# A change to a kernel

A Trainium2 kernel in Tile. Each change is traced through the code before it is run; then its result is given, and at the end why.

## The inputs

From the reference program:

~~~python
D_MODEL = 2048
BATCH = 1
SEQ = 512
DEPTH = 2
GRID_W = 64
CTX_LEN = 256
HEAD_DIM = 128
Q_BLOCK = 128
ROPE_BASE = 10000.0
EPS = 1e-6
NEG_INF = -1e30
A_HEADS = 8
A_QK_DIM = 64
A_V_DIM = 128
B_HEADS = 8
B_KV_HEADS = 2
WINDOW = 128
NBAND = (WINDOW + Q_BLOCK - 1) // Q_BLOCK
PAD = NBAND * Q_BLOCK
BAND = (2 * NBAND + 1) * Q_BLOCK
C_HEADS = 8
C_KV_HEADS = 2
D_HEADS = 8
D_Q_RANK = 512
D_KV_RANK = 256
D_NOPE = 128
D_ROPE = 64
D_V = 128
A_Q = A_HEADS * 2 * A_QK_DIM
A_K = A_HEADS * 2 * A_QK_DIM
A_V = A_HEADS * A_V_DIM
A_IN = A_Q + A_K + A_V
B_Q = B_HEADS * HEAD_DIM
B_K = B_KV_HEADS * HEAD_DIM
B_V = B_KV_HEADS * HEAD_DIM
B_IN = B_Q + B_K + B_V
C_Q = C_HEADS * HEAD_DIM
C_K = C_KV_HEADS * HEAD_DIM
C_V = C_KV_HEADS * HEAD_DIM
C_IN = C_Q + C_K + C_V
D_IN = D_Q_RANK + D_KV_RANK + D_ROPE
MIX_WIDTH = A_HEADS * A_V_DIM + B_HEADS * HEAD_DIM
EVEN_IN = A_IN + B_IN + MIX_WIDTH
ODD_IN = C_IN + D_IN + MIX_WIDTH
N_EVEN = (DEPTH + 1) // 2
N_ODD = DEPTH // 2
def setup_inputs(seed: int = 0) -> dict:
    key = jax.random.key(seed)
    ks = jax.random.split(key, 23)
    n = lambda k, shape, s: jax.random.normal(k, shape, jnp.float32) * s
    gain = lambda k, shape: 1.0 + 0.02 * jax.random.normal(k, shape, jnp.float32)
    return {
        "x": n(ks[0], (BATCH, SEQ, D_MODEL), 1.0),
        "c": n(ks[1], (BATCH, D_MODEL), 1.0),
        "ctx": n(ks[2], (BATCH, CTX_LEN, D_MODEL), 1.0),
        "c_ctx": n(ks[3], (D_MODEL,), 1.0),
        "w_mod": n(ks[4], (DEPTH, D_MODEL, 3 * D_MODEL), 0.5 * D_MODEL ** -0.5),
        "b_mod": n(ks[5], (DEPTH, 3 * D_MODEL), 0.01),
        "norm_g": gain(ks[6], (DEPTH, D_MODEL)),
        "w_o": n(ks[7], (DEPTH, MIX_WIDTH, D_MODEL), MIX_WIDTH ** -0.5),
        "final_g": gain(ks[8], (D_MODEL,)),
        "e_w_in": n(ks[9], (N_EVEN, D_MODEL, EVEN_IN), D_MODEL ** -0.5),
        "a_lam_q1": n(ks[10], (N_EVEN, A_QK_DIM), 0.1),
        "a_lam_k1": n(ks[11], (N_EVEN, A_QK_DIM), 0.1),
        "a_lam_q2": n(ks[12], (N_EVEN, A_QK_DIM), 0.1),
        "a_lam_k2": n(ks[13], (N_EVEN, A_QK_DIM), 0.1),
        "a_sub_g": gain(ks[14], (N_EVEN, A_V_DIM)),
        "b_sink": n(ks[15], (N_EVEN, B_HEADS), 1.0),
        "o_w_in": n(ks[16], (N_ODD, D_MODEL, ODD_IN), D_MODEL ** -0.5),
        "c_q_g": gain(ks[17], (N_ODD, HEAD_DIM)),
        "c_k_g": gain(ks[18], (N_ODD, HEAD_DIM)),
        "d_q_a_g": gain(ks[19], (N_ODD, D_Q_RANK)),
        "d_kv_a_g": gain(ks[20], (N_ODD, D_KV_RANK)),
        "d_w_q_b": n(ks[21], (N_ODD, D_Q_RANK, D_HEADS * (D_NOPE + D_ROPE)), D_Q_RANK ** -0.5),
        "d_w_kv_b": n(ks[22], (N_ODD, D_KV_RANK, D_HEADS * (D_NOPE + D_V)), D_KV_RANK ** -0.5),
    }
def setup_inputs(seed=0):
    import zlib
    import numpy as np
    out = dict(_drawn_inputs(seed))
    spreads = {}
    factors = {'b_mod': 8.0,
     'norm_g': 8.0,
     'final_g': 23.87,
     'a_lam_q1': 8.0,
     'a_lam_k1': 3.508,
     'a_lam_q2': 200.0,
     'a_lam_k2': 3.92,
     'a_sub_g': 8.0,
     'b_sink': 8.0,
     'c_q_g': 8.0,
     'c_k_g': 8.0,
     'd_q_a_g': 8.0,
     'd_kv_a_g': 8.0,
     'd_w_q_b': 5.155}
    for name, (base, spread) in spreads.items():
        noise = np.random.default_rng([zlib.crc32(name.encode()), seed]).standard_normal(out[name].shape)
        drawn = base * np.exp(spread * noise) if base else spread * noise
        out[name] = __import__('jax').numpy.asarray(drawn.astype(out[name].dtype))
    for name, factor in factors.items():
        out[name] = (out[name] * factor).astype(out[name].dtype)
    return out
~~~

## The kernel

This version passes the check below. Parts that the changes do not touch are left out, as marked.

~~~python
from contextlib import ExitStack
import numpy as np
import concourse.bass as bass
import concourse.tile as tile
from concourse import mybir
from concourse._compat import with_exitstack
F32 = mybir.dt.float32
F32R = mybir.dt.float32r
AF = mybir.ActivationFunctionType
ALU = mybir.AluOpType
AX = mybir.AxisListType
PSUM = bass.MemoryType.PSUM
DRAM = bass.MemoryType.DRAM
P = 128
D_MODEL = 2048
NCH = D_MODEL // P
SEQ = 512
CTX = 256
TOK = SEQ + CTX
EPS = 1e-6
NEG = -1e30
GRID_W = 64
A_Q0, A_K0, A_V0 = 0, 1024, 2048
B_Q0, B_K0, B_V0 = 3072, 4096, 4352
E_G0 = 4608
C_Q0, C_K0, C_V0 = 0, 1024, 1280
D_CQ0, D_CKV0, D_KPE0 = 1536, 2048, 2304
O_G0 = 2368
LAM_INIT = 0.2
V_C, V_CC, V_NG, V_SUB, V_CQ, V_CK, V_QA, V_KVA, V_FG = 0, 16, 32, 64, 65, 66, 67, 71, 73
NV1 = 89
@with_exitstack
def trunk_kernel(ctx: ExitStack, tc: tile.TileContext, T):
    nc = tc.nc
    out = T["out"]
    const = ctx.enter_context(tc.tile_pool(name="const", bufs=1))
    hp = ctx.enter_context(tc.tile_pool(name="hp", bufs=32))
# ... lines 38 to 57 stand in the diff
        return hp.tile([P, TOK], dt, tag="hT", name=name)
    x0d = [dr.tile([P, TOK], F32, name=f"x0d{j}") for j in range(NCH)]
# ... lines 60 to 92 stand in the diff
    sth = const.tile([P, 32], F32, name="sth")
    nc.scalar.activation(sth, vcol[:, 0:32], AF.Tanh, scale=0.5)
    nc.vector.tensor_scalar(sth, sth, 1.0, 0.5, op0=ALU.add, op1=ALU.mult)
    for v in range(2):
        nc.vector.tensor_tensor(
            sil[:, :, v:v + 1].rearrange("p a b -> p (a b)"),
            sth[:, 16 * v:16 * v + 16], vcol[:, 16 * v:16 * v + 16], op=ALU.mult)
    ones = const.tile([P, P], F32, name="ones")
    nc.vector.memset(ones, 1.0)
    epsc = const.tile([P, 1], F32, name="epsc")
    nc.vector.memset(epsc, EPS)
# ... lines 104 to 134 stand in the diff
    def ascale(l, k, v):
        return modc[l][:, NCH + k, v:v + 1]
# ... lines 137 to 142 stand in the diff
    def sub(o, a, h):
        nc.vector.tensor_tensor(o, a, h.bitcast(F32), op=ALU.subtract)
    def rstd_rows(acc, n, dim, pool_tile):
# ... lines 146 to 170 stand in the diff
                    nc.tensor.transpose(out=tp[:, 128 * (t - t0):128 * (t - t0) + 128],
                                        in_=xt[t][:, 128 * i:128 * i + 128], identity=ident)
                if t0 == 0:
# ... lines 174 to 180 stand in the diff
                sq = tmp("sq")
                nc.scalar.square(sq, xk)
# ... lines 183 to 189 stand in the diff
                                    op0=ALU.mult, op1=ALU.add)
        h = hslot(f"h{l}_{k}")
        lo = hslot(f"l{l}_{k}")
# ... lines 193 to 268 stand in the diff
        nc.scalar.copy(qa[0:64, :n], r[0:64, :n])
        nc.scalar.copy(qb[64:128, :n], r[64:128, :n])
        sub(qa[64:128, :n], r[0:64, :n], qa[0:64, :n])
        sub(qb[0:64, :n], r[64:128, :n], qb[64:128, :n])
        return qa, qb
    def k_stacks(r, mk):
        ka, kb, kh = mk("ka"), mk("kb"), mk("kh")
# ... lines 276 to 281 left out
    def split(r, n, mk, name):
        h, lo = mk(name + "h"), mk(name + "l")
        nc.scalar.copy(h[:, :n], r[:, :n])
        sub(lo[:, :n], r[:, :n], h[:, :n])
        return h, lo
    def v_tokens(pl, pc, mk):
        ev = tmp("ev")
        nc.scalar.copy(ev[:, :512], pl)
# ... lines 290 to 296 stand in the diff
            sub(vl[:, c0:c1], tp[:, :c1 - c0], vh[:, c0:c1])
        return vh, vl
    def silu2(pl, pc, mk):
        sg = mk("sg")
        for ps, c0, c1 in ((pl, 0, 512), (pc, 512, 768)):
            if ps is None:
                continue
            th = tmp("th")
            nc.scalar.activation(th[:, :c1 - c0], ps, AF.Tanh, scale=0.5)
            nc.vector.scalar_tensor_tensor(sg[:, c0:c1], th[:, :c1 - c0], 1.0, ps, op0=ALU.add, op1=ALU.mult)
        return sg
    def scores(passes, lo, hi, masks=()):
        S = pss.tile([P, 1024], F32, name="S")
        c0 = 512 - 128 * (hi - lo)
# ... lines 311 to 322 left out
    def softmax(S, c0, scale, sink=None):
# ... lines 324 to 348 left out
            tp = pst.tile([P, 512], F32, name="T")
# ... lines 350 to 368 left out
    for i, nme in enumerate(("a_lam_q1", "a_lam_k1", "a_lam_q2", "a_lam_k2")):
# ... lines 370 to 375 left out
    for i in range(2):
        nc.vector.tensor_tensor(lamr[:, 2 * i, :], lamr[:, 2 * i, :], lamr[:, 2 * i + 1, :], op=ALU.mult)
        nc.vector.reduce_sum(lam2[:, i:i + 1], lamr[:, 2 * i, :], axis=AX.X)
    nc.scalar.activation(lam2, lam2, AF.Exp)
    nlam = const.tile([P, 1], F32, name="nlam")
# ... lines 381 to 389 stand in the diff
                pt = p_tiles()
                for u, t in enumerate(pr):
                    c = slice(128 * t, 128 * t + 128)
                    lo, hi = (0, 4) if t < 4 else (4, 4)
                    S, c0 = scores([(qa[0:64, c], kh[0:64]), (qa[:, c], ka)], lo, hi)
                    e1, r1 = softmax(S, c0, 0.125)
                    S, c0 = scores([(qb[64:128, c], kh[64:128]), (qb[:, c], kb)], lo, hi)
                    e2, r2 = softmax(S, c0, 0.125)
                    nc.vector.tensor_tensor(r2, r2, nlam, op=ALU.mult)
                    nc.vector.tensor_scalar(e2[:, c0:768], e2[:, c0:768], r2, None, op0=ALU.mult)
                    nc.vector.scalar_tensor_tensor(e1[:, c0:768], e1[:, c0:768], r1, e2[:, c0:768],
# ... lines 401 to 415 stand in the diff
        nc.sync.dma_start(yd[l][j][:, :n], t_all[:, :n])
# ... lines 417 to 440 stand in the diff
                masks = ([(t - 1, 0)] if t > 0 else []) + ([(t + 1, 1)] if t < 3 else [])
            else:
                lo, hi, masks = 4, 4, []
            pt = p_tiles()
            for u, h in enumerate(pr):
                S, c0 = scores(passes3(*qs[u], kh, kl, t), lo, hi, masks)
# ... lines 447 to 449 left out
            O = pso.tile([P, 512], F32, name="O")
# ... lines 451 to 454 left out
    for g in range(2):
        r = roped(*proj(w, B_K0 + 128 * g), 128)
        kh, kl = split(r, TOK, slotr, "k")
        tick()
        vh, vl = v_tokens(*proj(w, B_V0 + 128 * g), slotr)
        tick()
        for p2 in range(2):
            pr = (4 * g + 2 * p2, 4 * g + 2 * p2 + 1)
            qs = []
            for h in pr:
                r = roped(*proj(w, B_Q0 + 128 * h), 128)
                qs.append(split(r, TOK, slotr, "q"))
# ... lines 467 to 483 stand in the diff
        nc.sync.dma_start(res, x0d[j])
        pl, pc = proj(T["w_o"][0], 128 * j, xs=ys)
        nx = slot("nx")
        nc.vector.scalar_tensor_tensor(nx[:, :512], pl, gatec(0, j, 0), res[:, :512], op0=ALU.mult, op1=ALU.add)
# ... lines 488 to 491 left out
        else:
            sq = tmp("sq")
            nc.scalar.square(sq, nx)
            nc.gpsimd.tensor_tensor(acc1, acc1, sq, op=ALU.add)
# ... lines 496 to 502 stand in the diff
        nc.sync.dma_start(xk, x1d[k])
        hT[k] = make_h(1, k, xk, rs1)
    w = T["o_w_in"][0]
    def full_attend(qfn, kfn, vh, vl, scale_of):
        O = pso.tile([P, 512], F32, name="O")
        for pi in range(2):
            pt = p_tiles()
            for u in range(2):
                t = 2 * pi + u
                S, c0 = scores(kfn(t), 0, 4)
                e, rd = softmax(S, c0, scale_of(t))
# ... lines 514 to 522 stand in the diff
        nc.scalar.square(sq[:, :512], pl)
        nc.scalar.square(sq[:, 512:768], pc)
        rs = tmp("rs")
        rstd_rows(sq, TOK, P, rs)
        kn = tmp("ev")
# ... lines 528 to 546 stand in the diff
            qsc = sm.tile([P, 8], F32, name="qsc", bufs=2)
# ... lines 548 to 612 stand in the diff
    def d_pe(p2):
        raw = wp.tile([P, 1024], F32, name="wraw", bufs=3)
        rv = raw[:, :512].rearrange("p (k c) -> p k c", k=4)
# ... lines 616 to 630 stand in the diff
            h = 2 * p2 + u
            pl, _ = proj(wq, 192 * h, xs=cqn, lat_only=True)
            ev = tmp("ev")
            nc.scalar.copy(ev[:, :512], pl)
            qh, ql = split(ev, 512, slotr, "q")
            pl, pc = proj(wkv, 256 * h, xs=kvn)
# ... lines 637 to 643 stand in the diff
                ps = passes3(qh, ql, kh, kl, t)
# ... lines 645 to 655 stand in the diff
    acc2 = fp.tile([P, 512], F32, name="acc2", bufs=1)
    for j in range(NCH):
        res = fp.tile([P, 512], F32, name="res2")
        nc.sync.dma_start(res, x1d[j][:, :512])
        pl, _ = proj(T["w_o"][1], 128 * j, xs=ys, lat_only=True)
        nx = fp.tile([P, 512], F32, name="nx2")
        nc.vector.scalar_tensor_tensor(nx, pl, gatec(1, j, 0), res, op0=ALU.mult, op1=ALU.add)
# ... lines 663 to 669 left out
        nc.vector.tensor_scalar(xg, nx, vcol[:, V_FG + j:V_FG + j + 1], None, op0=ALU.mult)
        tp = pst.tile([P, 512], F32, name="T")
        for t in range(4):
            nc.tensor.transpose(out=tp[:, 128 * t:128 * t + 128], in_=xg[:, 128 * t:128 * t + 128], identity=ident)
# ... lines 674 to 680 stand in the diff
    fr = sm.tile([P, 8], F32, name="fr", bufs=1)
    nc.scalar.activation(fr, mp[:, :8], AF.Sqrt, bias=epsc, scale=1.0 / D_MODEL)
    nc.vector.reciprocal(fr, fr)
    for t in range(4):
        if t % 2:
            nc.scalar.mul(xo[t], xo[t], fr[:, 2 * t:2 * t + 1])
# ... lines 687 to 695 stand in the diff
    inv = (np.float32(10000.0) ** (-np.arange(n, dtype=np.float32) / np.float32(n))).astype(np.float32)
    row = (tok // GRID_W).astype(np.float32)
    col = (tok % GRID_W).astype(np.float32)
    ang = np.concatenate([row[:, None] * inv[None], col[:, None] * inv[None]], axis=-1)
    cos = np.cos(ang).astype(np.float32).T
    sin = np.sin(ang).astype(np.float32).T
# ... lines 702 to 704 left out
def _constants():
    cos64, sin64 = _angles(64)
    cos128, sin128 = _angles(128)
    i = np.arange(P)[:, None]
    j = np.arange(P)[None, :]
    tri = np.concatenate([np.where(j >= i, 0.0, NEG), np.where(j <= i, 0.0, NEG)], axis=1).astype(np.float32)
    sel = np.zeros((P, 2), np.float32)
# ... lines 712 to 733 stand in the diff
~~~

## The check

Each version is built for the chip and then run in the instruction-level simulator with its race detector on. The run must end, and the outputs must be finite and agree with the reference within bounds. A version can fail by a data race, a semaphore race, a deadlock, NaN or inf, wrong values, a read of memory that it has not written, or a refusal by the build. The simulator fills memory that was never written with NaN and refuses most reads of bytes that still belong to an earlier tile. Tile gives a tile its slot at its first write; tiles of one tag take their slots in the order in which the code first writes them, while other ready work may be reordered; a deadlock over slots is found when the kernel is built.

## Change 1, to the kernel above

~~~diff
--- before.py
+++ after.py
@@ -38,20 +38,23 @@
     wp = ctx.enter_context(tc.tile_pool(name="wp", bufs=4))
     sm = ctx.enter_context(tc.tile_pool(name="sm", bufs=6))
     dr = ctx.enter_context(tc.tile_pool(name="dr", bufs=1, space=DRAM))
-    psj = ctx.enter_context(tc.tile_pool(name="psj", bufs=2, space=PSUM))
+    psj = ctx.enter_context(tc.tile_pool(name="psj", bufs=3, space=PSUM))
     pss = ctx.enter_context(tc.tile_pool(name="pss", bufs=1, space=PSUM))
     pst = ctx.enter_context(tc.tile_pool(name="pst", bufs=2, space=PSUM))
     pso = ctx.enter_context(tc.tile_pool(name="pso", bufs=1, space=PSUM))
-    psm = ctx.enter_context(tc.tile_pool(name="psm", bufs=1, space=PSUM))
     att = ExitStack()
     s3 = att.enter_context(tc.tile_pool(name="s3", bufs=10))
-    tm = att.enter_context(tc.tile_pool(name="tm", bufs=4))
+    tm = att.enter_context(tc.tile_pool(name="tm", bufs=3))
     ep = att.enter_context(tc.tile_pool(name="ep", bufs=3))
     pp = att.enter_context(tc.tile_pool(name="pp", bufs=1))
     def slot(name):
         return s3.tile([P, TOK], F32, tag="s3", name=name)
     def slotr(name):
         return s3.tile([P, TOK], F32R, tag="s3", name=name)
+    def oslot(name):
+        return s3.tile([P, TOK], F32, tag="o", name=name, bufs=2)
+    def sgslot(name):
+        return s3.tile([P, TOK], F32, tag="sg", name=name, bufs=2)
     def tmp(name):
         return tm.tile([P, TOK], F32, tag="tmp", name=name)
     def hslot(name, dt=F32R):
@@ -60,33 +63,19 @@
     x1d = [dr.tile([P, TOK], F32, name=f"x1d{j}") for j in range(NCH)]
     yd = [[dr.tile([P, TOK], F32, name=f"yd{l}_{j}") for j in range(NCH)] for l in range(2)]
     sgd = [dr.tile([P, SEQ], F32, name=f"sgd{j}") for j in range(8)]
-    def cload(name, shape):
-        t = const.tile(shape, F32, name=f"c_{name}")
-        nc.sync.dma_start(t, T[name])
-        return t
-    ident = cload("ident", [P, P])
-    vrow1 = tmp("vrow1")
-    vrow2 = tmp("vrow2")
-    def rows(dst, at, ap, n):
-        nc.sync.dma_start(dst[at:at + n, :P], ap)
-    rows(vrow1, V_C, T["c"].rearrange("o (r p) -> (o r) p", p=P), 16)
-    rows(vrow1, V_CC, T["c_ctx"].rearrange("(r p) -> r p", p=P), 16)
-    rows(vrow1, V_NG, T["norm_g"].rearrange("l (r p) -> (l r) p", p=P), 32)
-    rows(vrow1, V_SUB, T["a_sub_g"], 1)
-    rows(vrow1, V_CQ, T["c_q_g"], 1)
-    rows(vrow1, V_CK, T["c_k_g"], 1)
-    rows(vrow1, V_QA, T["d_q_a_g"].rearrange("o (r p) -> (o r) p", p=P), 4)
-    rows(vrow1, V_KVA, T["d_kv_a_g"].rearrange("o (r p) -> (o r) p", p=P), 2)
-    rows(vrow1, V_FG, T["final_g"].rearrange("(r p) -> r p", p=P), 16)
-    rows(vrow2, 0, T["b_mod"].rearrange("l (r p) -> (l r) p", p=P), 96)
-    sel = cload("sel", [P, 2])
+    vrow = tmp("vrow")
+    nc.sync.dma_start(vrow[:, 0:256].rearrange("p (a b) -> p a b", a=2), T["vec"].rearrange("(a p) b -> p a b", p=P))
+    cid = const.tile([P, P + 2], F32, name="cid")
+    nc.sync.dma_start(cid, T["cid"])
+    ident = cid[:, 0:P]
+    sel = cid[:, P:P + 2]
     vcol = const.tile([P, NV1], F32, name="vcol")
     bmod = const.tile([P, 96], F32, name="bmod")
     tp = pst.tile([P, 512], F32, name="T")
-    nc.tensor.transpose(out=tp[:, :NV1], in_=vrow1[:NV1, :P], identity=ident[:NV1, :NV1])
+    nc.tensor.transpose(out=tp[:, :NV1], in_=vrow[:NV1, 0:P], identity=ident[:NV1, :NV1])
     nc.vector.tensor_copy(vcol, tp[:, :NV1])
     tp = pst.tile([P, 512], F32, name="T")
-    nc.tensor.transpose(out=tp[:, :96], in_=vrow2[:96, :P], identity=ident[:96, :96])
+    nc.tensor.transpose(out=tp[:, :96], in_=vrow[:96, P:2 * P], identity=ident[:96, :96])
     nc.vector.tensor_copy(bmod, tp[:, :96])
     sil = const.tile([P, NCH, 32], F32, name="sil")
     nc.vector.memset(sil, 0.0)
@@ -104,31 +93,30 @@
     modc = [const.tile([P, 3 * NCH, 2], F32, name=f"modc{l}") for l in range(2)]
     def mod_block(l, b):
         src = T["w_mod"][l].rearrange("(g r p) c -> p r g c", r=4, p=P)
-        acc = psm.tile([P, 512], F32, name="M")
+        acc = pst.tile([P, 512], F32, name="T")
         for r in range(4):
-            for gp in range(2):
-                raw = wp.tile([P, 1024], F32, name="wraw", bufs=3)
-                rv = raw.rearrange("p (g c) -> p g c", g=2)
-                nc.sync.dma_start(rv, src[:, r, 2 * gp:2 * gp + 2, 512 * b:512 * b + 512])
-                for g in range(2):
-                    j = 2 * gp + g
-                    nc.tensor.matmul(acc[32 * j:32 * j + 32, :], lhsT=sil[:, 4 * j + r, :], rhs=rv[:, g, :],
-                                     start=(r == 0), stop=(r == 3), tile_position=(0, 32 * j))
-        asb = sm.tile([P, 512], F32, name="asb", bufs=1)
-        nc.scalar.copy(asb, acc)
-        mp = psm.tile([P, 512], F32, name="M")
-        for i in range(4):
+            tag, bufs = ("wraw", 3) if not hT and r % 2 else ("mraw", 2)
+            raw = wp.tile([P, 1024], F32, tag=tag, name=tag, bufs=bufs)
+            rv = raw.rearrange("p (g c) -> p g c", g=4)
+            nc.sync.dma_start(rv, src[:, r, :, 256 * b:256 * b + 256])
+            for j in range(4):
+                nc.tensor.matmul(acc[32 * j:32 * j + 32, :256], lhsT=sil[:, 4 * j + r, :], rhs=rv[:, j, :],
+                                 start=(r == 0), stop=(r == 3), tile_position=(0, 32 * j))
+        asb = sm.tile([P, 256], F32, name="asb", bufs=1)
+        nc.scalar.copy(asb, acc[:, :256])
+        mp = pst.tile([P, 512], F32, name="T")
+        for i in range(2):
             nc.tensor.matmul(mp[:, 2 * i:2 * i + 2], lhsT=asb[:, 128 * i:128 * i + 128], rhs=sel,
                              start=True, stop=True)
-        dst = modc[l][:, 4 * b:4 * b + 4, :]
+        dst = modc[l][:, 2 * b:2 * b + 2, :]
         nc.vector.tensor_tensor(
-            dst, mp[:, 0:8].rearrange("p (a b) -> p a b", b=2),
-            bmod[:, 48 * l + 4 * b:48 * l + 4 * b + 4].unsqueeze(2).broadcast_to([P, 4, 2]), op=ALU.add)
-        if 4 <= b < 8:
-            k0 = 4 * (b - 4)
+            dst, mp[:, 0:4].rearrange("p (a b) -> p a b", b=2),
+            bmod[:, 48 * l + 2 * b:48 * l + 2 * b + 2].unsqueeze(2).broadcast_to([P, 2, 2]), op=ALU.add)
+        if 8 <= b < 16:
+            k0 = 2 * (b - 8)
             nc.vector.scalar_tensor_tensor(
                 dst, dst, 1.0,
-                vcol[:, V_NG + 16 * l + k0:V_NG + 16 * l + k0 + 4].unsqueeze(2).broadcast_to([P, 4, 2]),
+                vcol[:, V_NG + 16 * l + k0:V_NG + 16 * l + k0 + 2].unsqueeze(2).broadcast_to([P, 2, 2]),
                 op0=ALU.add, op1=ALU.mult)
     def shift(l, k, v):
         return modc[l][:, k, v:v + 1]
@@ -137,6 +125,7 @@
     def gatec(l, k, v):
         return modc[l][:, 2 * NCH + k, v:v + 1]
     bg = []
+    hT = []
     def background():
         if bg:
             mod_block(*bg.pop(0))
@@ -146,25 +135,61 @@
         for c0, c1 in ((0, 512), (512, n)):
             if c1 <= c0:
                 continue
-            mp = psm.tile([P, 512], F32, name="M")
+            mp = pst.tile([P, 512], F32, name="T")
             nc.tensor.matmul(mp[:, :c1 - c0], lhsT=ones, rhs=acc[:, c0:c1], start=True, stop=True)
             nc.scalar.activation(pool_tile[:, c0:c1], mp[:, :c1 - c0], AF.Sqrt, bias=epsc, scale=1.0 / dim)
         nc.vector.reciprocal(pool_tile[:, :n], pool_tile[:, :n])
+    def wsplit(rv, nk, cols=P):
+        res = []
+        for k0 in range(0, nk, 4):
+            n = min(4, nk - k0)
+            wh = wp.tile([P, 4, P], F32R, name="wh", bufs=4)
+            wl = wp.tile([P, 4, P], F32R, name="wl", bufs=4)
+            for c in range(0, P, cols):
+                nc.scalar.copy(wh[:, :n, c:c + cols], rv[:, k0:k0 + n, :])
+                sub(wl[:, :n, c:c + cols], rv[:, k0:k0 + n, :], wh[:, :n, c:c + cols])
+            res += [(wh[:, i, :], wl[:, i, :]) for i in range(n)]
+        return res
+    def wraw(src, nk, cols=P):
+        raw = wp.tile([P, 1024], F32, name="wraw", bufs=3)
+        rv = raw[:, :nk * cols].rearrange("p (k c) -> p k c", k=nk)
+        nc.sync.dma_start(rv, src.rearrange("(k p) c -> p k c", p=P))
+        return rv
+    def mm_step(lat, cx, wk, xk, first, last):
+        wh, wl = wk
+        xh, xl = xk
+        regs = [(lat, 0, 512)] + ([(cx, 512, 768)] if cx is not None else [])
+        for o, c0, c1 in regs:
+            nc.tensor.matmul(o, lhsT=wh, rhs=xh[:, c0:c1], start=first, stop=False)
+            nc.tensor.matmul(o, lhsT=wh, rhs=xl[:, c0:c1], start=False, stop=False)
+        for o, c0, c1 in regs:
+            nc.tensor.matmul(o, lhsT=wl, rhs=xh[:, c0:c1], start=False, stop=last)
+    def proj(w, col, xs=None, lat_only=False, cols=P):
+        xs = hT if xs is None else xs
+        n = len(xs)
+        lat = psj.tile([P, 512], F32, name="J")
+        cx = None if lat_only else psj.tile([P, 512], F32, name="J")[:, :256]
+        for k0 in range(0, n, 8):
+            nk = min(8, n - k0)
+            ws = wsplit(wraw(w[128 * k0:128 * (k0 + nk), col:col + cols], nk, cols), nk, cols)
+            for i in range(nk):
+                mm_step(lat, cx, ws[i], xs[k0 + i], k0 + i == 0, k0 + i == n - 1)
+        return lat, cx
     def xrows(t, d0):
         if t < 4:
             return T["x"][0, 128 * t:128 * t + 128, d0:d0 + 512]
         return T["ctx"][0, 128 * (t - 4):128 * (t - 4) + 128, d0:d0 + 512]
-    acc = slot("acc")
+    acc = ep.tile([P, TOK], F32, name="e")
     xT = []
     for dg in range(4):
         xt = []
         for t in range(6):
-            a = slot("xin")
+            a = hslot("xin", F32)
             nc.sync.dma_start(a[:, :512], xrows(t, 512 * dg))
             xt.append(a)
         for i in range(4):
             k = 4 * dg + i
-            xk = hslot(f"xT{k}", F32) if k < NCH - 1 else slot("xT")
+            xk = slot("xT") if k < 10 else hslot("xT", F32)
             for t0, t1 in ((0, 4), (4, 6)):
                 tp = pst.tile([P, 512], F32, name="T")
                 for t in range(t0, t1):
@@ -174,7 +199,6 @@
                     nc.vector.tensor_copy(xk[:, 0:512], tp)
                 else:
                     nc.vector.tensor_copy(xk[:, 512:768], tp[:, :256])
-            nc.sync.dma_start(x0d[k], xk)
             if k == 0:
                 nc.scalar.square(acc, xk)
             else:
@@ -183,7 +207,7 @@
                 nc.gpsimd.tensor_tensor(acc, acc, sq, op=ALU.add)
             xT.append(xk)
     def make_h(l, k, xk, rs):
-        xn = xk
+        xn = tmp("xn")
         (nc.gpsimd if k % 3 else nc.vector).tensor_tensor(xn, xk, rs, op=ALU.mult)
         for v, (c0, c1) in enumerate(((0, 512), (512, 768))):
             nc.vector.tensor_scalar(xn[:, c0:c1], xn[:, c0:c1], ascale(l, k, v), shift(l, k, v),
@@ -193,76 +217,65 @@
         nc.scalar.copy(h, xn)
         sub(lo, xn, h)
         return h, lo
-    rs0 = tmp("rs0")
+    rs0 = ep.tile([P, TOK], F32, name="e")
     rstd_rows(acc, TOK, D_MODEL, rs0)
-    hT = [None] * NCH
+    w = T["e_w_in"][0]
+    s_start = pss.tile([P, 1024], F32, name="S")
+    o_start = pso.tile([P, 512], F32, name="O")
+    start_cols = (A_K0, A_Q0, A_V0)
+    start_ps = [(psj.tile([P, 512], F32, name="J"), cx)
+                for cx in (s_start[:, 0:256], s_start[:, 512:768], o_start[:, 0:256])]
+    def mod_group(b):
+        for bb in (2 * b, 2 * b + 1):
+            mod_block(0, 8 + bb)
+            mod_block(0, bb)
+    hs = [None] * NCH
+    mod_group(0)
     for b in range(4):
-        mod_block(0, 4 + b)
-        mod_block(0, b)
-        for i in range(4):
-            hT[4 * b + i] = make_h(0, 4 * b + i, xT[4 * b + i], rs0)
+        if b < 3:
+            mod_group(b + 1)
+        for k in range(4 * b, 4 * b + 4):
+            hs[k] = make_h(0, k, xT[k], rs0)
+            nc.sync.dma_start(x0d[k], xT[k])
+        for (lat, cx), col in zip(start_ps, start_cols):
+            ws = wsplit(wraw(w[512 * b:512 * b + 512, col:col + 128], 4), 4)
+            for i in range(4):
+                k = 4 * b + i
+                mm_step(lat, cx, ws[i], hs[k], k == 0, k == NCH - 1)
     xT = None
-    bg.extend([(0, b) for b in range(8, 12)] + [(1, b) for b in (4, 0, 5, 1, 6, 2, 7, 3, 8, 9, 10, 11)])
-    cos64 = cload("cos64", [P, SEQ])
-    sin64 = cload("sin64", [P, SEQ])
-    cos128 = cload("cos128", [P, SEQ])
-    sin128 = cload("sin128", [P, SEQ])
+    hT.extend(hs)
+    bg.extend([(0, b) for b in range(16, 24)])
+    for b in range(8):
+        bg.extend([(1, 8 + b), (1, b)])
+    bg.extend([(1, b) for b in range(16, 24)])
+    cs = {}
+    def load_cs(dim):
+        for nme in ("cos", "sin"):
+            t = const.tile([P, SEQ], F32, tag=nme, name=f"{nme}{dim}")
+            nc.sync.dma_start(t, T[f"{nme}{dim}"])
+            cs[nme] = t
+    load_cs(64)
     tri = tmp("tri")
     nc.sync.dma_start(tri[:, :2 * P], T["tri"])
     trir = const.tile([P, 2 * P], F32R, name="trir")
     nc.scalar.copy(trir, tri[:, :2 * P])
     identr = const.tile([P, P], F32R, name="identr")
     nc.scalar.copy(identr, ident)
-    def wpiece(src, nk, nc_cols):
-        raw = wp.tile([P, 1024], F32, name="wraw", bufs=3)
-        n = nk * nc_cols
-        rv = raw[:, :n].rearrange("p (k c) -> p k c", k=nk)
-        nc.sync.dma_start(rv, src.rearrange("(k p) c -> p k c", p=P))
-        wh = wp.tile([P, 1024], F32R, name="wh")
-        wl = wp.tile([P, 1024], F32R, name="wl")
-        nc.scalar.copy(wh[:, :n], raw[:, :n])
-        sub(wl[:, :n], raw[:, :n], wh[:, :n])
-        return (wh[:, :n].rearrange("p (k c) -> p k c", k=nk), wl[:, :n].rearrange("p (k c) -> p k c", k=nk))
-    def wcols(w, col, nk=NCH):
-        res = []
-        for k0 in range(0, nk, 8):
-            n = min(8, nk - k0)
-            wh, wl = wpiece(w[128 * k0:128 * (k0 + n), col:col + 128], n, 128)
-            res += [(wh[:, i, :], wl[:, i, :]) for i in range(n)]
-        return res
-    def mm_region(ws, xs, c0, c1):
-        ps = psj.tile([P, 512], F32, name="J")
-        n = len(ws)
-        for k in range(n):
-            wh, wl = ws[k]
-            xh, xl = xs[k]
-            o = ps[:, :c1 - c0]
-            nc.tensor.matmul(o, lhsT=wh, rhs=xh[:, c0:c1], start=(k == 0), stop=False)
-            nc.tensor.matmul(o, lhsT=wh, rhs=xl[:, c0:c1], start=False, stop=False)
-            nc.tensor.matmul(o, lhsT=wl, rhs=xh[:, c0:c1], start=False, stop=(k == n - 1))
-        return ps[:, :c1 - c0]
-    def proj(w, col, xs=None, lat_only=False):
-        xs = hT if xs is None else xs
-        ws = wcols(w, col, len(xs))
-        lat = mm_region(ws, xs, 0, 512)
-        cx = None if lat_only else mm_region(ws, xs, 512, 768)
-        return lat, cx
-    def rope_into(r, ev, dim):
-        cos, sin = (cos64, sin64) if dim == 64 else (cos128, sin128)
+    def rope(r, dim):
+        cos, sin = cs["cos"], cs["sin"]
         hd = dim // 2
         t2 = tmp("t2")
         for g in range(0, P, dim):
-            nc.vector.tensor_tensor(t2[g + hd:g + dim, :512], ev[g:g + hd, :512], sin[g:g + hd, :], op=ALU.mult)
-            nc.vector.tensor_tensor(t2[g:g + hd, :512], ev[g + hd:g + dim, :512], sin[g + hd:g + dim, :], op=ALU.mult)
-        nc.gpsimd.tensor_tensor(r[:, :512], ev[:, :512], cos, op=ALU.mult)
+            nc.vector.tensor_tensor(t2[g + hd:g + dim, :512], r[g:g + hd, :512], sin[g:g + hd, :], op=ALU.mult)
+            nc.vector.tensor_tensor(t2[g:g + hd, :512], r[g + hd:g + dim, :512], sin[g + hd:g + dim, :], op=ALU.mult)
+        nc.gpsimd.tensor_tensor(r[:, :512], r[:, :512], cos, op=ALU.mult)
         nc.gpsimd.tensor_tensor(r[:, :512], r[:, :512], t2[:, :512], op=ALU.add)
     def roped(pl, pc, dim):
-        ev = tmp("ev")
-        nc.scalar.copy(ev[:, :512], pl)
         r = tmp("r")
-        rope_into(r, ev, dim)
+        nc.scalar.copy(r[:, :512], pl)
         if pc is not None:
             nc.scalar.copy(r[:, 512:768], pc)
+        rope(r, dim)
         return r
     def q_stacks(r, n, mk):
         qa, qb = mk("qa"), mk("qb")
@@ -290,7 +303,7 @@
         nc.scalar.copy(ev[:, 512:768], pc)
         vh, vl = mk("vh"), mk("vl")
         for c0, c1 in ((0, 512), (512, 768)):
-            tp = pst.tile([P, 512], F32, name="T")
+            tp = psj.tile([P, 512], F32, name="J")
             for c in range(c0, c1, 128):
                 nc.tensor.transpose(out=tp[:, c - c0:c - c0 + 128], in_=ev[:, c:c + 128], identity=ident)
             nc.scalar.copy(vh[:, c0:c1], tp[:, :c1 - c0])
@@ -381,9 +394,8 @@
     nc.vector.scalar_tensor_tensor(nlam, lam2[:, 1:2], -LAM_INIT, lam2[:, 0:1], op0=ALU.add, op1=ALU.subtract)
     subc = const.tile([P, 1], F32, name="subc")
     nc.vector.tensor_scalar(subc, vcol[:, V_SUB:V_SUB + 1], 0.5 * (1.0 - LAM_INIT), None, op0=ALU.mult)
-    w = T["e_w_in"][0]
     def a_attend(qa, qb, ka, kb, kh, vh, vl):
-        t_all = slot("oA")
+        t_all = oslot("oA")
         for reg, pairs, n in ((0, ((0, 1), (2, 3)), 512), (512, ((4, 5),), 256)):
             O = pso.tile([P, 512], F32, name="O")
             for pi, pr in enumerate(pairs):
@@ -401,15 +413,16 @@
                                                    op0=ALU.mult, op1=ALU.add)
                     p_transpose(e1, c0, pt, u)
                 av(O[:, 256 * pi:256 * pi + 256], vh, vl, pt, range(6) if reg == 0 else range(4, 6))
-            sq = tmp("sq")
-            nc.scalar.square(sq[:, :n], O[:, :n])
-            mp = psm.tile([P, 512], F32, name="M")
+            ov = t_all[:, reg:reg + n]
+            nc.scalar.copy(ov, O[:, :n])
+            sq = ep.tile([P, 512], F32, name="sqA", bufs=1)
+            nc.scalar.square(sq[:, :n], ov)
+            mp = pst.tile([P, 512], F32, name="T")
             nc.tensor.matmul(mp[:, :n], lhsT=ones, rhs=sq[:, :n], start=True, stop=True)
-            rs = tmp("rs")
+            rs = ep.tile([P, 512], F32, name="rsA", bufs=1)
             nc.scalar.activation(rs[:, :n], mp[:, :n], AF.Sqrt, bias=epsc, scale=1.0 / P)
             nc.vector.reciprocal(rs[:, :n], rs[:, :n])
-            nc.vector.scalar_tensor_tensor(t_all[:, reg:reg + n], O[:, :n], subc, rs[:, :n],
-                                           op0=ALU.mult, op1=ALU.mult)
+            nc.vector.scalar_tensor_tensor(ov, ov, subc, rs[:, :n], op0=ALU.mult, op1=ALU.mult)
         return t_all
     def finish(l, j, t_all, sg, n):
         nc.gpsimd.tensor_tensor(t_all[:, :n], t_all[:, :n], sg[:, :n], op=ALU.mult)
@@ -417,24 +430,26 @@
     nblk = [0]
     def tick():
         nblk[0] += 1
-        if nblk[0] % 4 == 0:
+        if nblk[0] % 2 == 0:
             background()
     for h in range(8):
-        r = roped(*proj(w, A_K0 + 128 * h), 64)
+        first = (lambda i, col: start_ps[i]) if h == 0 else (lambda i, col: proj(w, col + 128 * h))
+        r = roped(*first(0, A_K0), 64)
         ka, kb, kh = k_stacks(r, slotr)
         tick()
-        r = roped(*proj(w, A_Q0 + 128 * h), 64)
+        r = roped(*first(1, A_Q0), 64)
         qa, qb = q_stacks(r, TOK, slotr)
         tick()
-        vh, vl = v_tokens(*proj(w, A_V0 + 128 * h), slotr)
+        vh, vl = v_tokens(*first(2, A_V0), slotr)
         tick()
         o = a_attend(qa, qb, ka, kb, kh, vh, vl)
-        sg = silu2(*proj(w, E_G0 + 128 * h), slot)
+        sg = silu2(*proj(w, E_G0 + 128 * h), sgslot)
         tick()
         finish(0, h, o, sg, TOK)
+    load_cs(128)
     SC128 = float(128 ** -0.5)
     def b_attend(pr, qs, kh, kl, vh, vl):
-        outs = [slot(f"oB{u}") for u in range(2)]
+        outs = [oslot(f"oB{u}") for u in range(2)]
         for t in range(6):
             if t < 4:
                 lo, hi = max(0, t - 1), min(4, t + 2)
@@ -467,17 +482,14 @@
                 tick()
             outs = b_attend(pr, qs, kh, kl, vh, vl)
             for u, h in enumerate(pr):
-                sg = silu2(*proj(w, E_G0 + 128 * (8 + h)), slot)
+                sg = silu2(*proj(w, E_G0 + 128 * (8 + h)), sgslot)
                 tick()
                 finish(0, 8 + h, outs[u], sg, TOK)
-    def load_y(l, n):
-        ys = []
-        for j in range(NCH):
-            y = tmp("yin")
-            nc.sync.dma_start(y[:, :n], yd[l][j][:, :n])
-            ys.append(split(y, n, hslot, "y"))
-        return ys
-    ys = load_y(0, TOK)
+    def load_y(l, j, n):
+        y = tmp("yin")
+        nc.sync.dma_start(y[:, :n], yd[l][j][:, :n])
+        return split(y, n, hslot, "y")
+    ys = [load_y(0, j, TOK) for j in range(NCH)]
     acc1 = slot("acc")
     for j in range(NCH):
         res = slot("res")
@@ -496,7 +508,7 @@
         tick()
     while bg:
         background()
-    rs1 = tmp("rs1")
+    rs1 = ep.tile([P, TOK], F32, name="e")
     rstd_rows(acc1, TOK, D_MODEL, rs1)
     for k in range(NCH):
         xk = slot("xk")
@@ -514,9 +526,36 @@
                 nc.vector.tensor_scalar(e, e, rd, None, op0=ALU.mult)
                 p_transpose(e, c0, pt, u)
             av(O[:, 256 * pi:256 * pi + 256], vh, vl, pt, range(6))
-        o = slot("oC")
+        o = oslot("oC")
         nc.scalar.mul(o[:, :512], O, 0.5)
         return o
+    def lowrank(ts, n, dim, v0):
+        acc = tmp("sq")
+        nc.scalar.square(acc[:, :n], ts[0][:, :n])
+        for t in ts[1:]:
+            sq = tmp("sq")
+            nc.scalar.square(sq[:, :n], t[:, :n])
+            nc.gpsimd.tensor_tensor(acc[:, :n], acc[:, :n], sq[:, :n], op=ALU.add)
+        rs = tmp("rs")
+        rstd_rows(acc, n, dim, rs)
+        for i, t in enumerate(ts):
+            nc.vector.scalar_tensor_tensor(t[:, :n], t[:, :n], vcol[:, v0 + i:v0 + i + 1], rs[:, :n],
+                                           op0=ALU.mult, op1=ALU.mult)
+    ckv, cq = [], []
+    def d_lowrank():
+        for i in range(2):
+            pl, pc = proj(w, D_CKV0 + 128 * i)
+            t = slot("ckv")
+            nc.scalar.copy(t[:, :512], pl)
+            nc.scalar.copy(t[:, 512:768], pc)
+            ckv.append(t)
+        for i in range(4):
+            pl, _ = proj(w, D_CQ0 + 128 * i, lat_only=True)
+            t = slot("cq")
+            nc.scalar.copy(t[:, :512], pl)
+            cq.append(t)
+        lowrank(ckv, TOK, 256, V_KVA)
+        lowrank(cq, 512, 512, V_QA)
     for g in range(2):
         pl, pc = proj(w, C_K0 + 128 * g)
         sq = tmp("sq")
@@ -528,19 +567,19 @@
         gk = vcol[:, V_CK:V_CK + 1]
         nc.vector.scalar_tensor_tensor(kn[:, :512], pl, gk, rs[:, :512], op0=ALU.mult, op1=ALU.mult)
         nc.vector.scalar_tensor_tensor(kn[:, 512:768], pc, gk, rs[:, 512:768], op0=ALU.mult, op1=ALU.mult)
-        r = rs
-        rope_into(r, kn, 128)
-        nc.gpsimd.tensor_copy(r[:, 512:768], kn[:, 512:768])
-        kh, kl = split(r, TOK, slotr, "k")
+        rope(kn, 128)
+        kh, kl = split(kn, TOK, slotr, "k")
         vh, vl = v_tokens(*proj(w, C_V0 + 128 * g), slotr)
         for hh in range(4):
             h = 4 * g + hh
+            if h == 7:
+                d_lowrank()
             pl, _ = proj(w, C_Q0 + 128 * h, lat_only=True)
             sq = tmp("sq")
             nc.scalar.square(sq[:, :512], pl)
             ev = tmp("ev")
-            nc.scalar.activation(ev[:, :512], pl, AF.Copy if False else AF.Identity, scale=vcol[:, V_CQ:V_CQ + 1])
-            mp = psm.tile([P, 512], F32, name="M")
+            nc.scalar.activation(ev[:, :512], pl, AF.Identity, scale=vcol[:, V_CQ:V_CQ + 1])
+            mp = psj.tile([P, 512], F32, name="J")
             for t in range(4):
                 nc.tensor.matmul(mp[:, 2 * t:2 * t + 2], lhsT=sq[:, 128 * t:128 * t + 128], rhs=ones[:, 0:2],
                                  start=True, stop=True)
@@ -548,65 +587,19 @@
             nc.scalar.activation(qsc, mp[:, :8], AF.Sqrt, bias=epsc, scale=1.0 / P)
             nc.vector.reciprocal(qsc, qsc)
             nc.vector.tensor_scalar(qsc, qsc, SC128, None, op0=ALU.mult)
-            r = tmp("r")
-            rope_into(r, ev, 128)
-            qh, ql = split(r, 512, slotr, "q")
+            rope(ev, 128)
+            qh, ql = split(ev, 512, slotr, "q")
             o = full_attend(None, lambda t: passes3(qh, ql, kh, kl, t), vh, vl,
                             lambda t: qsc[:, 2 * t:2 * t + 1])
-            sg = silu2(*proj(w, O_G0 + 128 * h, lat_only=True), slot)
+            sg = silu2(*proj(w, O_G0 + 128 * h, lat_only=True), sgslot)
             finish(1, h, o, sg, 512)
-    for h in range(8):
-        sg = silu2(*proj(w, O_G0 + 128 * (8 + h), lat_only=True), slot)
-        nc.sync.dma_start(sgd[h], sg[:, :512])
-    ws = []
-    for k0 in (0, 8):
-        raw = wp.tile([P, 1024], F32, name="wraw", bufs=3)
-        rv = raw[:, :512].rearrange("p (k c) -> p k c", k=8)
-        nc.sync.dma_start(rv, w[128 * k0:128 * k0 + 1024, D_KPE0:D_KPE0 + 64].rearrange("(k p) c -> p k c", p=P))
-        wh = wp.tile([P, 1024], F32R, name="wh")
-        wl = wp.tile([P, 1024], F32R, name="wl")
-        hv = wh.rearrange("p (k d c) -> p k d c", k=8, d=2)
-        lv = wl.rearrange("p (k d c) -> p k d c", k=8, d=2)
-        for d in range(2):
-            nc.scalar.copy(hv[:, :, d, :], rv)
-            sub(lv[:, :, d, :], rv, hv[:, :, d, :])
-        wh = wh.rearrange("p (k c) -> p k c", k=8)
-        wl = wl.rearrange("p (k c) -> p k c", k=8)
-        ws += [(wh[:, i, :], wl[:, i, :]) for i in range(8)]
-    r = roped(mm_region(ws, hT, 0, 512), mm_region(ws, hT, 512, 768), 64)
-    kr = slot("kr")
-    nc.gpsimd.tensor_copy(kr, r)
-    ckv = []
-    for i in range(2):
-        pl, pc = proj(w, D_CKV0 + 128 * i)
-        t = slot("ckv")
-        nc.scalar.copy(t[:, :512], pl)
-        nc.scalar.copy(t[:, 512:768], pc)
-        ckv.append(t)
-    cq = []
-    for i in range(4):
-        pl, _ = proj(w, D_CQ0 + 128 * i, lat_only=True)
-        t = slot("cq")
-        nc.scalar.copy(t[:, :512], pl)
-        cq.append(t)
-    def lowrank(ts, n, dim, v0, name):
-        acc = tmp("sq")
-        nc.scalar.square(acc[:, :n], ts[0][:, :n])
-        for t in ts[1:]:
-            sq = tmp("sq")
-            nc.scalar.square(sq[:, :n], t[:, :n])
-            nc.gpsimd.tensor_tensor(acc[:, :n], acc[:, :n], sq[:, :n], op=ALU.add)
-        rs = tmp("rs")
-        rstd_rows(acc, n, dim, rs)
-        res = []
-        for i, t in enumerate(ts):
-            nc.vector.scalar_tensor_tensor(t[:, :n], t[:, :n], vcol[:, v0 + i:v0 + i + 1], rs[:, :n],
-                                           op0=ALU.mult, op1=ALU.mult)
-            res.append(split(t, n, hslot, name))
-        return res
+            sg = silu2(*proj(w, O_G0 + 128 * (8 + h), lat_only=True), sgslot)
+            nc.sync.dma_start(sgd[h], sg[:, :512])
+    load_cs(64)
+    kr = roped(*proj(w, D_KPE0, cols=64), 64)
+    kvn = [split(t, TOK, hslot, "kv") for t in ckv]
     kra, krb, krh = k_stacks(kr, hslot)
-    kvn = lowrank(ckv, TOK, 256, V_KVA, "kv")
-    cqn = lowrank(cq, 512, 512, V_QA, "cq")
+    cqn = [split(t, 512, hslot, "cq") for t in cq]
     wq = T["d_w_q_b"][0]
     wkv = T["d_w_kv_b"][0]
     SC192 = float(192 ** -0.5)
@@ -616,15 +609,13 @@
         for u in range(2):
             c0 = 192 * (2 * p2 + u) + 128
             nc.sync.dma_start(rv[:, :, 64 * u:64 * u + 64], wq[:, c0:c0 + 64].rearrange("(k p) c -> p k c", p=P))
-        wh = wp.tile([P, 1024], F32R, name="wh")
-        wl = wp.tile([P, 1024], F32R, name="wl")
-        nc.scalar.copy(wh[:, :512], raw[:, :512])
-        sub(wl[:, :512], raw[:, :512], wh[:, :512])
-        hv = wh[:, :512].rearrange("p (k c) -> p k c", k=4)
-        lv = wl[:, :512].rearrange("p (k c) -> p k c", k=4)
-        ps = mm_region([(hv[:, i, :], lv[:, i, :]) for i in range(4)], cqn, 0, 512)
+        ws = wsplit(rv, 4)
+        ps = psj.tile([P, 512], F32, name="J")
+        for i in range(4):
+            mm_step(ps, None, ws[i], cqn[i], i == 0, i == 3)
         r = roped(ps, None, 64)
         return q_stacks(r, 512, slotr)
+    ys, ysd = [], []
     for p2 in range(4):
         qa, qb = d_pe(p2)
         for u in range(2):
@@ -637,7 +628,7 @@
             ev = tmp("ev")
             nc.scalar.copy(ev[:, :512], pl)
             nc.scalar.copy(ev[:, 512:768], pc)
-            kh, kl = split(ev, TOK, slotr, "k")
+            kh, kl = split(ev, TOK, hslot, "k")
             vh, vl = v_tokens(*proj(wkv, 256 * h + 128, xs=kvn), slotr)
             def passes(t):
                 c = slice(128 * t, 128 * t + 128)
@@ -645,11 +636,19 @@
                 if u == 0:
                     return ps + [(qa[0:64, c], krh[0:64]), (qa[:, c], kra)]
                 return ps + [(qb[64:128, c], krh[64:128]), (qb[:, c], krb)]
-            sg = slot("sg")
+            sg = sgslot("sg")
             nc.sync.dma_start(sg[:, :512], sgd[h])
             o = full_attend(None, passes, vh, vl, lambda t: SC192)
-            finish(1, 8 + h, o, sg, 512)
-    ys = load_y(1, 512)
+            if h < 6:
+                finish(1, 8 + h, o, sg, 512)
+            else:
+                nc.gpsimd.tensor_tensor(o[:, :512], o[:, :512], sg[:, :512], op=ALU.mult)
+                ysd.append(o)
+            if 0 < h < 6:
+                ys.append(load_y(1, h - 1, 512))
+    for j in range(len(ys), 14):
+        ys.append(load_y(1, j, 512))
+    ys += [split(o, 512, hslot, "y") for o in ysd]
     att.close()
     fp = ctx.enter_context(tc.tile_pool(name="fp", bufs=3))
     xo = [fp.tile([P, D_MODEL], F32, name=f"xo{t}", bufs=1) for t in range(4)]
@@ -674,7 +673,7 @@
         for t in range(4):
             (nc.scalar.copy if t % 2 else nc.vector.tensor_copy)(
                 xo[t][:, 128 * j:128 * j + 128], tp[:, 128 * t:128 * t + 128])
-    mp = psm.tile([P, 512], F32, name="M")
+    mp = pst.tile([P, 512], F32, name="T")
     for t in range(4):
         nc.tensor.matmul(mp[:, 2 * t:2 * t + 2], lhsT=acc2[:, 128 * t:128 * t + 128], rhs=ones[:, 0:2],
                          start=True, stop=True)
@@ -687,9 +686,9 @@
         else:
             nc.vector.tensor_scalar(xo[t], xo[t], fr[:, 2 * t:2 * t + 1], None, op0=ALU.mult)
         nc.sync.dma_start(out[0, 128 * t:128 * t + 128, :], xo[t])
-_INS = ["x", "c", "ctx", "c_ctx", "w_mod", "b_mod", "norm_g", "w_o", "final_g", "e_w_in", "a_lam_q1", "a_lam_k1",
-        "a_lam_q2", "a_lam_k2", "a_sub_g", "b_sink", "o_w_in", "c_q_g", "c_k_g", "d_q_a_g", "d_kv_a_g", "d_w_q_b",
-        "d_w_kv_b"]
+_VECS = ["c", "c_ctx", "norm_g", "a_sub_g", "c_q_g", "c_k_g", "d_q_a_g", "d_kv_a_g", "final_g"]
+_INS = ["x", "ctx", "w_mod", "w_o", "e_w_in", "a_lam_q1", "a_lam_k1", "a_lam_q2", "a_lam_k2", "b_sink", "o_w_in",
+        "d_w_q_b", "d_w_kv_b"]
 def _angles(dim):
     tok = np.arange(SEQ)
     n = dim // 4
@@ -712,22 +711,23 @@
     for g in range(4):
         sel[32 * g, 0] = 1.0
         sel[32 * g + 1, 1] = 1.0
-    return {"ident": np.eye(P, dtype=np.float32), "cos64": cos64, "sin64": sin64, "cos128": cos128,
-            "sin128": sin128, "tri": tri, "sel": sel}
+    return {"cos64": cos64, "sin64": sin64, "cos128": cos128,
+            "sin128": sin128, "tri": tri, "cid": np.concatenate([np.eye(P, dtype=np.float32), sel], axis=1)}
 def kernel(**inputs):
     import concourse.bacc as bacc
     from concourse.bass_utils import run_bass_kernel_spmd
     nc = bacc.Bacc("TRN2", target_bir_lowering=False, num_devices=1, dynamic_dma_scratch_size=1024)
     arrays, T = {}, {}
-    for name in _INS:
-        a = np.ascontiguousarray(inputs[name])
+    vec = np.concatenate([np.asarray(inputs[n]).reshape(-1, P) for n in _VECS]
+                         + [np.zeros((P - NV1, P), np.float32)]
+                         + [np.asarray(inputs["b_mod"]).reshape(-1, P), np.zeros((P - 96, P), np.float32)])
+    loaded = {n: np.ascontiguousarray(inputs[n]) for n in _INS}
+    loaded.update(vec=vec, **_constants())
+    for name, a in loaded.items():
         arrays[f"in_{name}_dram"] = a
-        T[name] = nc.dram_tensor(f"in_{name}_dram", a.shape, mybir.dt.from_np(a.dtype), kind="ExternalInput").ap()
-    for name, a in _constants().items():
-        arrays[f"const_{name}"] = a
-        T[name] = nc.dram_tensor(f"const_{name}", a.shape, F32, kind="ExternalInput").ap()
+        T[name] = nc.dram_tensor(f"in_{name}_dram", a.shape, F32, kind="ExternalInput").ap()
     T["out"] = nc.dram_tensor("out_0_dram", (1, SEQ, D_MODEL), F32, kind="ExternalOutput").ap()
-    with tile.TileContext(nc) as tc:
+    with tile.TileContext(nc, schedule_with_timeline_sim=True) as tc:
         trunk_kernel(tc, T)
     r = run_bass_kernel_spmd(nc, [arrays], core_ids=[0])
     return r.results[0]["out_0_dram"]
~~~

### Trace

1. Hunks in order.
- Pools: `psj` 2→3 banks, `psm` removed, `tm` 4→3; new tags `o`, `sg` (2 slots each) in `s3`.
- Vector loads merged into `vec`/`vrow`; `cid` holds `ident` and `sel`.
- `mod_block`: 256-column blocks, PSUM tag T, new tag `mraw`, reads `hT`.
- `rstd_rows` to T; new `wsplit`, `wraw`, `mm_step`, `proj`; `wh`/`wl` shrink to [P,4,P].
- `xin` moves to `hT`; `xT` 0–9 in `s3`, 10–15 in `hT`; `acc`, `rs0`, `rs1` in tag `e`.
- `make_h` uses a tmp; head-0 projections in `start_ps`; `x0d` store moved.
- cos/sin share tags; `rope` in place; `v_tokens` transposes into J.
- `a_attend` with `sqA`, `rsA`; tick every 2.
- Layer 1: `d_lowrank` at h==7, gates interleaved, `kh`/`kl` in `hT`, early `load_y`.
- Host: `vec`, `cid`, `schedule_with_timeline_sim=True`.

2. PSUM. J 3 + S 2 + T 2 + O 1 = 8 banks. It fits exactly.

3. SBUF per partition, as change against the passing version. `wh`/`wl` 32768→16384 (−16384). `mraw` +8192. `o`+`sg` +12288. `tm` −3072. `sqA`+`rsA` +4096. cos/sin 8192→4096 (−4096). `asb` −1024. Net 0. Tag `e` is assumed to exist in `softmax`; that line is left out.

4. `vec`. Rows: 16+16+32+1+1+1+4+2+16 = 89 = NV1, in the order of the V_ offsets, then 39 zero rows; 96 `b_mod` rows, then 32 zero rows. `(a p) b -> p a b` puts `b_mod` in `vrow[:, P:2P]`. Both transposes read written bytes.

5. `mod_block`. 6144/256 = 24 blocks; shift 0–7, scale 8–15, gate 16–23. b=8: `dst` chunks 16,17, `k0`=0; b=15: chunks 30,31, `k0`=14. Row index is g·512+r·128+p, chunk 4g+r, matching `sil[:, 4*j+r]`. The four groups write different quadrants of one bank; the Trainium skill (PSUM — Partial Sum Buffer) states that such groups are independent. `hT = []` is bound before the first call. `mod_group(b)` covers chunks 4b..4b+3. `bg` holds 32 entries; ticks are 32+28+16 = 76, giving 38 pops. Gate blocks of layer 0 pop by tick 16, before `gatec(0, …)`.

6. `hT` slots at the start (32). 24 `xin` plus 6 `xT` = 30 allocations; `xin` frees after its transposes. With free-slot allocation, k=10 needs 22 h/l + 6 `xT` = 28. k=13: `xT` 13,14,15 live + 28 = 31. k=14: 2 + 30 = 32. k=15: `xT15` and 30 h/l are live, `h15` takes slot 32, and `l15` needs `xT15` released. The DMA depends only on `xT15`, touches no first write of the tag, and may be reordered; `sub` waits for it without a cycle.

7. `start_ps`. Three J tiles hold all of J through the b loop; `mod_block` uses only T. The cx regions sit in S bank 0, S bank 1 and O, one group per bank. h=0: `roped(first(0))` frees J0, `roped(first(1))` frees J1 and S. `v_tokens` copies `pl` out and then takes `tp` from J. O is read before `a_attend` first writes its O. `wh` has 4 slots with one needed per step. No cycle appears.

8. `proj`. `lat` and `cx` take two J; `v_tokens` takes the third and then a freed one. `start=first` on each region's first matmul, `stop=last` on the `wl` one. With `cols=64`, `rv` is [P,8,64] and is copied into both halves, which reproduces the old duplication.

9. `tm` with 3 slots. C key: `sq`, `rs`, `kn` = 3; `t2` takes `sq`'s slot after the `rstd_rows` matmuls. C query: `sq`, `ev`, `t2` = 3. `lowrank`: `acc`, `sq`, then `rs` after `sq` frees. After `kr`, no tmp is taken until `k_stacks` has read it, apart from lines left out. Tag `e`: `acc`, `rs0` are both dead before the first softmax. Closed within 3.

10. `rope` in place. The GpSimd overwrite of `r` follows the two VectorE reads as a tracked WAR. Columns 512:768 stay as copied. `load_cs(128)` comes after the last 64-wide use in layer A; `load_cs(64)` precedes `kr` and `d_pe`. B and C use 128. Each reload reuses one slot after its readers finish.

11. `s3` at h==7 (10 slots). Live from g=1: `kh`, `kl`, `vh`, `vl` = 4, needed by head 7's attention. `d_lowrank` adds `ckv`×2 and `cq`×4: 10. Head 6's `qh`/`ql` free on their own. Then `qh, ql = split(ev, 512, slotr, "q")` for h=7 needs slots 11 and 12. Which of the 10 can be released?
- `kh`, `kl`, `vh`, `vl`: only after head 7's `full_attend`, which needs `qh`.
- `ckv`, `cq`: after `kvn = [split(t, TOK, hslot, "kv") …]` and `cqn`, which need free `hT` slots.

12. Can `hT` give slots without `qh`? All 32 hold layer-1 h/l. Their remaining readers are `proj(w, O_G0+128*7)`, `proj(w, O_G0+128*15)` and `proj(w, D_KPE0, cols=64)`. These may run ahead if their slots come free.
- Tag `sg`: the first gate tile of h=7 is held until `finish`, after attention. Available.
- Tag `tmp`: `ev` is held by the blocked split. `t2` frees, and each `th` frees after its `scalar_tensor_tensor`. `r` and `t2` for `kr` fit beside `ev`: 3.
- J: `pl` and `mp` free after `sq`, `ev`, `qsc`; the gate outputs free after `silu2`; the KPE `lat`/`cx` follow. The KPE matmuls free `hT` pair by pair.
- `kvn` then takes 4 `hT` slots and releases both `ckv` tiles. `qh`, `ql` get their two slots.

So step 11 is a wait, not a cycle, provided that later work overtakes the blocked write. `kvn` placed ahead of `k_stacks` frees exactly the two slots needed first.

13. D loop. `hT`: `kvn` 4 + k stacks 3 + `cqn` 8 = 15; `kh`/`kl` 2; 5 early `ys` 10: 27. After the loop `kvn`, `cqn` and the stacks die, and `ys` reaches 32 as head 7 finishes; those writes wait on readers that do not depend on them. `load_y(1, h-1)` reads `yd[1][0..4]`, written in C; 5..13 are written by `finish`. `ysd` holds both `o` slots: h=6, h=7, split afterwards as indices 14, 15. `s3` live: `qa`, `qb`, `qh`, `ql`, `vh`, `vl` = 6. Within limits.

14. `a_attend`: `ov` copied from O, squared, scaled in place; same arithmetic as before. `outs` in B takes both `o` slots after head 7's `finish`.

15. Weighing. No certain fault follows from the printed lines. The riskiest access is head 7's `qh` write with `s3` full; it is closed by the `kvn` split, reached through the reordering in step 12. Second is `l15` waiting on the `x0d[15]` store. If the scheduler does not overtake, a slot deadlock at build is the failure. SBUF growth is zero. The forecast is a pass.

Verdict before the run: it passes the check (chance of passing: 62 in 100).

### Result

The version passed the check.

## Why change 1 passed

A near version deadlocked:

~~~text
DeadlockException: Deadlock detected!
Tile mraw_507 (needed by I-508, InstDMACopy from kernel.py::97) is waiting for a slot of tag 'mraw' (without tag= or offset=, a tile's tag is its name) of pool 'wp' (bufs=2); all of that tag's slots are held by mraw_475, mraw_487.
Tile xT15_447 (needed by I-453, InstTensorCopy from kernel.py::195) is waiting for a slot of tag 's3' of pool 's3' (bufs=15); all of that tag's slots are held by xT0_203, xT10_365, xT11_379, xT12_405, xT13_419, xT14_433, xT1_215, xT2_229, xT3_243, xT4_269, xT5_283, xT6_297, xT7_311, xT8_337, xT9_351.
[cut]
~~~

From that version to this one (the hunks that bear on the fault; 16 others are left out):

~~~diff
--- before.py
+++ after.py
@@ -44,6 +44,6 @@
     pso = ctx.enter_context(tc.tile_pool(name="pso", bufs=1, space=PSUM))
     att = ExitStack()
-    s3 = att.enter_context(tc.tile_pool(name="s3", bufs=15))
-    tm = att.enter_context(tc.tile_pool(name="tm", bufs=4))
+    s3 = att.enter_context(tc.tile_pool(name="s3", bufs=10))
+    tm = att.enter_context(tc.tile_pool(name="tm", bufs=3))
     ep = att.enter_context(tc.tile_pool(name="ep", bufs=3))
     pp = att.enter_context(tc.tile_pool(name="pp", bufs=1))
@@ -186,5 +190,5 @@
         for i in range(4):
             k = 4 * dg + i
-            xk = slot(f"xT{k}")
+            xk = slot("xT") if k < 10 else hslot("xT", F32)
             for t0, t1 in ((0, 4), (4, 6)):
                 tp = pst.tile([P, 512], F32, name="T")
~~~

The tightest place is the start-up phase, where all 16 `xT` tiles stay live together. Each one is read by `make_h`, which needs `rs0`. `rs0` comes from `rstd_rows(acc, TOK, D_MODEL, rs0)`, and `acc` sums the squares of all 16 chunks. No `xT` tile can be released before the last has been written and squared.

The line that keeps this right is `xk = slot("xT") if k < 10 else hslot("xT", F32)`. It puts 10 tiles in the 10 slots of tag `s3` and 6 in tag `hT`, where the `xin` tiles free after their transposes. The kernel before the change had the same protection: 15 in `hT`, one in `s3`.

The near version wrote `xk = slot(f"xT{k}")` with `bufs=15`. Its message shows `xT15_447` waiting for a slot of tag `s3`, held by `xT0` to `xT14`: 15 holders, each waiting for `rs0`, which needs `xT15`. The `mraw_507` wait is likely a consequence; the message is cut. That build gives no program.

The rule, from the code and the message: tiles that must all be written before any of them is released need that many slots in their tag. Head 7's `qh` with `s3` full is only a wait, since the later `kvn` split releases both `ckv` tiles. The pass settles nothing about the chip.

The trace in hindsight. The forecast was right. Steps 11 and 12 decided it: `s3` holds 4 + 6 = 10 tiles at h==7, and the `kvn` split frees two. The pass settles that the build finds no cycle there, nor at `l15` waiting on the `x0d[15]` store, and that SBUF fits.

Step 5 miscounts the ticks. The B loop prints 2 + 2·4 = 10 `tick()` calls per `g`, 20 in all, not 28. The total is 32+20+16 = 68 ticks and 34 pops, not 76 and 38. 

The trace never tested that `xT` 0–9 fill `s3` exactly until `rs0` exists; step 6 counted only the `hT` side (recounted: 28, 31, 32). Steps 3 and 9 rested on left-out lines: tag `e` in `softmax` and the rest of `k_stacks`. The conclusion of step 5 survives the recount: 34 pops cover the 32 entries, and `while bg: background()` would drain any rest.

To carry over. When a change moves tiles between pool tags ahead of a reduction that needs all of them, count per tag the tiles that must be written before the first can be released, and compare with `bufs`. Where a tag is full, find the reader that frees a slot and check that it does not depend on the waiting write.
